# A change to a kernel

A Trainium2 kernel in raw Bass. Each change is traced through the code before it is run; then its result is given, and at the end why.

## The inputs

From the reference program:

~~~python
D_MODEL = 1024
BATCH = 1
SEQ = 256
DEPTH = 1
DEC_BATCH = 8
DEC_SEQ = 4
PAST_LEN = 256
PAGE_SIZE = 128
HEAD_DIM = 64
DSA_GROUPS = ((128, 1), (512, 4), (2048, 16))
DSA_HEADS = 4
DSA_BLOCK = 128
MOBA_HEADS = 4
MOBA_BLOCK = 256
MOBA_TOPK = 3
MOBA_Q_CHUNK = 64
ROT_DIM = HEAD_DIM // 4
ROPE_THETA = 500000.0
D_FF = -(-8 * D_MODEL // (3 * 256)) * 256
N_DSA_GROUPS = len(DSA_GROUPS)
DSA_WIDTH = N_DSA_GROUPS * DSA_HEADS * HEAD_DIM
DSA_OUT = DSA_HEADS * HEAD_DIM
MOBA_WIDTH = MOBA_HEADS * HEAD_DIM
W_IN_SPLITS = [DSA_WIDTH, 2 * DSA_WIDTH, 3 * DSA_WIDTH, 3 * DSA_WIDTH + MOBA_WIDTH,
               3 * DSA_WIDTH + 2 * MOBA_WIDTH, 3 * DSA_WIDTH + 3 * MOBA_WIDTH,
               3 * DSA_WIDTH + 3 * MOBA_WIDTH + D_MODEL]
W_IN_COLS = 3 * DSA_WIDTH + 3 * MOBA_WIDTH + 2 * D_MODEL
LN_EPS = 1e-5
ALPHA = (2 * DEPTH) ** 0.25
BETA = (8 * DEPTH) ** -0.25
kernel_name = "dilated_moba_gated_deepnorm_decoder_step"
_drawn_inputs = setup_inputs
def setup_inputs(seed: int = 0) -> dict:
    key = jax.random.key(seed)
    ks = jax.random.split(key, 24)
    f32 = jnp.float32
    nrm = lambda k, shape, s: jax.random.normal(k, shape, f32) * s
    n_pages = PAST_LEN // PAGE_SIZE
    n_used = DEC_BATCH * n_pages
    n_phys = n_used + max(1, n_used // 4)
    page_table = jax.random.permutation(ks[0], n_phys)[:n_used].reshape(DEC_BATCH, n_pages).astype(jnp.int32)
    lw = [min(w, PAST_LEN) for w, _ in DSA_GROUPS]
    return {
        'x_prompt': nrm(ks[1], (BATCH, SEQ, D_MODEL), 1.0),
        'x_sample': nrm(ks[2], (DEC_BATCH, DEC_SEQ, D_MODEL), 1.0),
        'cache_kv_a0': nrm(ks[3], (DEPTH, DEC_BATCH, lw[0], 2, DSA_HEADS, HEAD_DIM), 1.0),
        'cache_kv_a1': nrm(ks[4], (DEPTH, DEC_BATCH, lw[1], 2, DSA_HEADS, HEAD_DIM), 1.0),
        'cache_kv_a2': nrm(ks[5], (DEPTH, DEC_BATCH, lw[2], 2, DSA_HEADS, HEAD_DIM), 1.0),
        'cache_kv_b': nrm(ks[6], (DEPTH, n_phys, PAGE_SIZE, 2, MOBA_HEADS, HEAD_DIM), 1.0),
        'page_table': page_table,
        'c_prompt': nrm(ks[7], (BATCH, D_MODEL), 1.0),
        'c_sample': nrm(ks[8], (DEC_BATCH, D_MODEL), 1.0),
        'w_ada': nrm(ks[9], (DEPTH, D_MODEL, 6 * D_MODEL), 0.5 * D_MODEL ** -0.5),
        'b_ada': nrm(ks[10], (DEPTH, 6 * D_MODEL), 0.02),
        'w_in': nrm(ks[11], (DEPTH, D_MODEL, W_IN_COLS), D_MODEL ** -0.5),
        'w_pa': nrm(ks[12], (DEPTH, DSA_OUT, D_MODEL), DSA_OUT ** -0.5),
        'w_pb': nrm(ks[13], (DEPTH, MOBA_WIDTH, D_MODEL), MOBA_WIDTH ** -0.5),
        'w_o': nrm(ks[14], (DEPTH, D_MODEL, D_MODEL), BETA * D_MODEL ** -0.5),
        'ln1_g': 1.0 + nrm(ks[15], (DEPTH, D_MODEL), 0.02),
        'ln1_b': nrm(ks[16], (DEPTH, D_MODEL), 0.02),
        'w_up': nrm(ks[17], (DEPTH, D_MODEL, 2 * D_FF), D_MODEL ** -0.5),
        'w_down': nrm(ks[18], (DEPTH, D_FF, D_MODEL), BETA * D_FF ** -0.5),
        'ln2_g': 1.0 + nrm(ks[19], (DEPTH, D_MODEL), 0.02),
        'ln2_b': nrm(ks[20], (DEPTH, D_MODEL), 0.02),
    }
def setup_inputs(seed=0):
    import zlib
    import numpy as np
    out = dict(_drawn_inputs(seed))
    spreads = {}
    factors = {'cache_kv_b': 6.395, 'ln1_g': 7.707, 'ln1_b': 7.771, 'ln2_g': 8.014, 'ln2_b': 8.339}
    for name, (base, spread) in spreads.items():
        noise = np.random.default_rng([zlib.crc32(name.encode()), seed]).standard_normal(out[name].shape)
        drawn = base * np.exp(spread * noise) if base else spread * noise
        out[name] = __import__('jax').numpy.asarray(drawn.astype(out[name].dtype))
    for name, factor in factors.items():
        out[name] = (out[name] * factor).astype(out[name].dtype)
    return out
~~~

## The kernel

This version passes the check below. Parts that the changes do not touch are left out, as marked.

~~~python
import math
from contextlib import ExitStack
import concourse.bass as bass
from concourse import mybir
from concourse.alu_op_type import AluOpType as ALU
F32 = mybir.dt.float32
F32R = mybir.dt.float32r
ACT = mybir.ActivationFunctionType
D = 1024
KT = D // 128
PROMPT = 256
DEC_B, DEC_T = 8, 4
SAMPLE = DEC_B * DEC_T
TOK = PROMPT + SAMPLE
PAST = 256
PAGE = 128
N_PAGES = PAST // PAGE
E = 64
ROT = E // 4
THETA = 500000.0
D_FF = -(-8 * D // (3 * 256)) * 256
# ... lines 22 to 29 left out
RAW = 3
SPLIT = 4
N_ADA0 = 8
MIX0 = N_ADA0
GATE0 = MIX0 + 24
# ... lines 35 to 38 left out
UP0 = ADA2 + 2
# ... lines 40 to 67 left out
    b, _, t = row_of(np.arange(128))
# ... lines 69 to 82 left out
C_ID, C_ONE, C_ADA = 0, 128, 256
C_COS = C_ADA + 16
C_SIN = C_COS + TOK
C_MS = C_SIN + TOK
# ... lines 87 to 92 left out
C_SEL = C_SELM + 8
C_END = C_SEL + SAMPLE
def constants():
# ... lines 96 to 100 left out
    c[:, C_COS:C_COS + TOK], c[:, C_SIN:C_SIN + TOK] = ropetables()
    c[:, C_MS:C_MS + 832] = sample_mask()
# ... lines 103 to 106 left out
    c[:, C_MB0:C_MB0 + 128] = prompt_mask(0, 3)
    c[:, C_EPS] = EPS
    b, h, t = row_of(np.arange(128))
    c[:, C_SELM:C_SELM + 8] = (b // 4 * 4 + h)[:, None] == np.arange(8)[None, :]
# ... lines 111 to 121 stand in the diff
    return t[:, bass.ds(blk, 1), :].rearrange("p a t -> p (a t)")
ADA_FIRST = (0, 4, 1, 5, 2, 6, 3, 7)
def ada_chunk(n):
    if n < MIX0:
        return ADA_FIRST[n]
    if n < GATE0:
        return N_ADA0 + (n - MIX0) // 2 if (n - MIX0) % 2 else None
    if ADA1 <= n < PAB0:
        return 20 + n - ADA1
    if ADA2 <= n < UP0:
        return 22 + n - ADA2
    return None
# ... lines 134 to 137 left out
FIRST_HALF = [sum(n_halves(m) for m in range(n)) for n in range(DOWN0 + 13)]
N_ADA_BEFORE = [sum(ada_chunk(m) is not None for m in range(n)) for n in range(DOWN0 + 13)]
H_MIX, H_GATE, H_PAB, H_WO, H_UP, H_DOWN, H_END = (FIRST_HALF[n] for n in (MIX0, GATE0, PAB0, WO0, UP0, DOWN0, DOWN0 + 12))
# ... lines 141 to 144 left out
        self.sem, self.n = sem, 0
# ... lines 146 to 148 left out
def q_blk(g, hp):
    return 2 * g + hp if g < 3 else 18 + hp
def k_blk(g, hp):
    return 6 + 2 * g + hp if g < 3 else 20 + hp
# ... lines 153 to 156 left out
UNITS = [(0, t, (h,)) for t in (1, 0) for h in range(4)] + [(1, t, (h, h + 1)) for t in (1, 0) for h in (0, 2)]
N_UNITS = len(UNITS)
def rows_before(u):
    return sum(len(heads) for _, _, heads in UNITS[:u])
def keys_of(u):
    br, t, _ = UNITS[u]
# ... lines 163 to 165 left out
def build(nc, x_prompt, x_sample, cache_a, cache_rows, cache_b, page_table, c_prompt, c_sample, w_ada, b_ada, w_in,
# ... lines 167 to 171 left out
    def sb(name, shape, dt=F32, offset=None):
        size = 4
        for n in shape[1:]:
            size *= n
        if offset is None:
            offset = at[0]
            at[0] += (size + 31) // 32 * 32
        return nc.alloc_sbuf_tensor_at(name, list(shape), dt, offset=offset), offset
    xT, _ = sb("xT", [128, KT, TOK])
    act_hi, _ = sb("act_hi", [128, KT, TOK], F32R)
    act_lo, _ = sb("act_lo", [128, KT, TOK], F32R)
    raw, _ = sb("raw", [128, RAW, 2048])
    w_hi, _ = sb("w_hi", [128, SPLIT, 1024], F32R)
    w_lo, _ = sb("w_lo", [128, SPLIT, 1024], F32R)
# ... lines 186 to 196 stand in the diff
    c_z, _ = sb("c_z", [128, KT, 32])
    small, _ = sb("small", [128, 128])
    rows, _ = sb("rows", [64, 128])
    pages, _ = sb("pages", [1, DEC_B * N_PAGES], mybir.dt.int32)
    x_tok, _ = sb("x_tok", [128, 3, D], F32, o_tok)
# ... lines 202 to 207 stand in the diff
    oT_hi, _ = sb("oT_hi", [128, 4, TOK], F32R, o_kT)
    oT_lo, _ = sb("oT_lo", [128, 4, TOK], F32R, o_qz)
    assert 4 * TOK <= 2 * 832 and 4 * TOK <= 4 * 2 * 4 * 48
    f_hi, _ = sb("f_hi", [128, FT, TOK], F32R, o_qkvg)
    f_lo, _ = sb("f_lo", [128, FT, TOK], F32R, o_qkvg + FT * TOK * 4)
    assert o_qkvg + 2 * FT * TOK * 4 <= o_tok
    ln_rows, _ = sb("ln_rows", [128, 2, D], F32, o_tok)
    y_tok, _ = sb("y_tok", [128, 3, D], F32, o_tok + 2 * D * 4)
    silu_t, _ = sb("silu_t", [128, 2, TOK], F32, o_tmp)
    f_t, _ = sb("f_t", [128, 2, TOK], F32, o_tmp + 2 * TOK * 4)
    rstd, _ = sb("rstd", [128, TOK], F32, o_tmp + 4 * TOK * 4)
    h_t, _ = sb("h_t", [128, 2, TOK], F32, o_tmp + 5 * TOK * 4)
    k_early, _ = sb("k_early", [128, 6, 256], F32, o_qkvg + 24 * TOK * 4)
    k_late, _ = sb("k_late", [128, 6, 256], F32, o_tmp + 3 * 768 * 4)
    v_more, _ = sb("v_more", [128, 6, 256], F32, o_kT)
    o_masked, _ = sb("o_masked", [128, 2, 512], F32, o_qkvg + 8 * TOK * 4)
    gated, _ = sb("gated", [128, 4, TOK], F32, o_tmp)
    shift, _ = sb("shift", [128, TOK], F32, o_tmp)
    off_mean, _ = sb("off_mean", [128, TOK], F32, o_tmp + TOK * 4)
    off_sq, _ = sb("off_sq", [128, TOK], F32, o_tmp + 2 * TOK * 4)
    h2_t, _ = sb("h2_t", [128, KT, TOK], F32, o_qkvg + 16 * TOK * 4)
    rope_t, _ = sb("rope_t", [128, 2, TOK], F32, o_tmp)
    ctok, _ = sb("ctok", [9, D], F32, o_tmp)
    lnp, _ = sb("lnp", [128, 80])
    st6, _ = sb("st6", [128, 3, 4, 6])
    ident = cst[:, C_ID:C_ID + 128]
    ones = cst[:, C_ONE:C_ONE + 128]
    assert at[0] <= nc.sbuf_usable_end
    psum = nc.alloc_psum_tensor("psum", [128, 8, 512], F32)
    def sem(name):
        return nc.alloc_semaphore(name)
    const_in, x_in, c_in, rows_in, pages_in = sem("const_in"), sem("x_in"), sem("c_in"), sem("rows_in"), sem("pages_in")
    ln_rows_in = sem("ln_rows_in")
# ... lines 241 to 247 stand in the diff
    c_zero, c_ready, ada_used, first_in = sem("c_zero"), sem("c_ready"), sem("ada_used"), sem("first_in")
    x_ready_act, x_ready_dve = sem("x_ready_act"), sem("x_ready_dve")
    rows_ready = sem("rows_ready")
# ... lines 251 to 254 left out
    qz_zero, qz_ready = sem("qz_zero"), sem("qz_ready")
    tok_turned, v_tok, k_tok = sem("tok_turned"), sem("v_tok"), sem("k_tok")
    kt_turned, kt_x, kt_y, scored_s = sem("kt_turned"), sem("kt_x"), sem("kt_y"), sem("scored_s")
    max_s, exp_s, prob_s = sem("max_s"), sem("exp_s"), sem("prob_s")
    probT_turned, probT_s, pv_s = sem("probT_turned"), sem("probT_s"), sem("pv_s")
# ... lines 260 to 274 left out
    masks_in, new_keys = sem("masks_in"), sem("new_keys")
# ... lines 276 to 284 left out
    w_in_v = w_in.rearrange("(k p) n -> p k n", p=128)
# ... lines 286 to 291 left out
    def raw8(slot):
        return raw[:, slot, :].rearrange("p (k n) -> p k n", k=8)
    def raw_half(n_static_slot, hh, by_rows):
        if by_rows:
# ... lines 296 to 308 stand in the diff
        return t[:, slot, :].rearrange("p (k n) -> p k n", k=8)
    def split_hi(act, nb, slot4, rslot, hh, need, by_rows=False):
        if isinstance(nb, int) and nb == 0:
            act.wait_ge(first_in, 16)
        else:
            act.wait_ge(raw_in[rslot], need)
        if not isinstance(nb, int) or nb >= SPLIT:
            act.wait_ge(half_used, nb - SPLIT + 1)
        nc.scalar.activation(part(w_hi, slot4, by_rows), raw_half(rslot, hh, by_rows), ACT.Copy).then_inc(hi_ready, 1)
# ... lines 318 to 331 left out
    def hi_static(act, nb):
        if nb in ALL:
            _, s, r, hh, by, need = ALL[nb]
            split_hi(act, nb, s, r, hh, need, by)
    def lo_static(dve, nb):
        if nb in ALL:
            _, s, r, hh, by, need = ALL[nb]
            split_lo(dve, nb, s, r, hh, by)
    PAB_BANK = (0, 1, 6, 3)
    SHIFT_BLOCKS = 2
# ... lines 342 to 347 left out
    def _(sp):
        sp.dma_start(cst[:, 0:C_COS], const[:, 0:C_COS]).then_inc(const_in, 16)
        sp.dma_start(ctok[0:1, :], c_prompt).then_inc(c_in, 16)
        sp.dma_start(ctok[1:9, :], c_sample).then_inc(c_in, 16)
        def free_slot(n):
            m = n - RAW
            if m >= 0 and ada_chunk(m) is not None:
                sp.wait_ge(ada_used, N_ADA_BEFORE[m] + 1)
            elif m >= 0:
                sp.wait_ge(lo_ready, FIRST_HALF[m + 1])
        def load(n, slot, src, dst):
            free_slot(n)
            sp.dma_start(dst, src).then_inc(raw_in[slot], 16)
        def load_ada(n):
            a = ada_chunk(n)
            load(n, n % RAW, w_ada_v[:, :, 256 * a:256 * a + 256], raw8(n % RAW))
        for n in range(MIX0):
            load_ada(n)
            if n == 0:
                sp.dma_start(rows[0:48, :], b_ada.rearrange("a (j p) -> (a j) p", p=128)).then_inc(rows_in, 16)
                sp.dma_start(rows[48:56, :], ln1_g.rearrange("a (j p) -> (a j) p", p=128)).then_inc(rows_in, 16)
                sp.dma_start(rows[56:64, :], ln1_b.rearrange("a (j p) -> (a j) p", p=128)).then_inc(rows_in, 16)
# ... lines 370 to 397 stand in the diff
            elif n < ADA1:
                col = 3072 + 256 * (n - GATE0)
                load(n, n % RAW, w_in_v[:, :, col:col + 256], raw8(n % RAW))
            elif n < WO0:
                j = n - PAB0
                dst = raw[:, n % RAW, :].rearrange("p (k n) -> p k n", k=4)
                load(n, n % RAW, w_pa_v[:, :, 512 * j:512 * j + 512], dst[:, 0:2, :])
                sp.dma_start(dst[:, 2:4, :], w_pb_v[:, :, 512 * j:512 * j + 512]).then_inc(raw_in[n % RAW], 16)
            elif n < ADA2:
                j = n - WO0
                load(n, n % RAW, w_o_v[:, :, 256 * j:256 * j + 256], raw8(n % RAW))
            else:
# ... lines 410 to 439 stand in the diff
                n = UP0 + k
                col = sp.snap((i * 3 + k // 2) * 256 + (D_FF if k % 2 == 0 else 0))
                sp.wait_ge(lo_ready, i * 12 + (H_UP + 2 * (k - RAW + 1)))
                sp.sem_inc(sp_past, 1)
                sp.dma_start(raw8(n % RAW), w_up_v[:, :, bass.ds(col, 256)]).then_inc(raw_in[n % RAW], 16)
        for n in range(UP0 + 6 * UP_TRIPS, DOWN0):
            load_static(n)
        for n in range(DOWN0, DOWN0 + 12):
            c, hcol = (n - DOWN0) % 6, (n - DOWN0) // 6
            nk = min(4, FT - 4 * c)
            dst = raw[:, n % RAW, 0:512 * nk].rearrange("p (k n) -> p k n", k=nk)
            load(n, n % RAW, w_down_v[:, 4 * c:4 * c + nk, 512 * hcol:512 * hcol + 512], dst)
        def store_prompt(t, c0, done):
            sp.wait_ge(done, t + 1)
            sp.dma_start(y_prompt[0, 128 * t:128 * t + 128, c0:c0 + 512], y_tok[:, t, c0:c0 + 512]).then_inc(y_stored, 16)
        store_prompt(0, 512, y_done)
        store_prompt(0, 0, y_done_pool)
        store_prompt(1, 512, y_done)
        sp.wait_ge(y_done, 3)
# ... lines 459 to 465 stand in the diff
        nc.tensor.matmul(out, hi_l, lo_r, start=False, stop=False, skip_group_check=True)
        return nc.tensor.matmul(out, lo_l, hi_r, start=False, stop=stop, skip_group_check=True)
    def unit_mm(pe, nb, slot, bank, rhs_ready=None, before=0):
        pe.wait_ge(lo_ready, nb + 1)
        wh, wl = part(w_hi, slot, False), part(w_lo, slot, False)
        for k in range(KT):
            if rhs_ready is not None:
                pe.wait_ge(rhs_ready, before + k + 1)
            mm = mm3(psum[:, bank, 0:TOK], wh[:, k, :], wl[:, k, :], act_hi[:, k, :], act_lo[:, k, :], k == 0, k == KT - 1)
        mm.then_inc(half_used, 1)
    def ada_bank(i):
        return {20: 5, 21: 4, 22: 7, 23: 5}.get(i, 5 + i % 3)
    def ada_mm(pe, n):
        i, slot, bank = N_ADA_BEFORE[n], n % RAW, ada_bank(N_ADA_BEFORE[n])
        pe.wait_ge(raw_in[slot], raw_need(n, slot))
        if i >= 3:
            pe.wait_ge(ada_mod, i - 2)
        for k in range(KT):
            q = 32 * (k % 4)
            mm = nc.tensor.matmul(psum[q:q + 32, bank, 0:256], c_z[:, k, :], raw8(slot)[:, k, :], start=(k < 4), stop=(k >= 4),
                                  skip_group_check=True)
        mm.then_inc(ada_used, 1)
    def ada_turn(pe, i):
        pe.wait_ge(ada_row, i + 1)
        for hh in range(2):
            mm = nc.tensor.matmul(psum[:, ada_bank(i), 256 + 9 * hh:256 + 9 * hh + 9], rowbuf[:, i % 3, 128 * hh:128 * hh + 128],
# ... lines 492 to 496 left out
    def _(pe):
# ... lines 498 to 525 left out
        for c in range(MIX_N):
            for hh in range(2):
                u = 2 * c + hh
                if c >= 1:
                    pe.wait_ge(acc_free[hh], c)
# ... lines 531 to 534 left out
        for j in range(8):
            g, hp = j // 2, j % 2
            if j == 1:
                pe.wait_ge(acc_free[0], 12)
                pe.wait_ge(acc_free[1], 12)
            for kind in range(2):
                bank = 2 * (1 - j % 2) + kind
                if kind == 0:
                    pe.wait_ge(acc_free[hp], v_blk(g, hp) // 2 + 1)
                    if j >= 2:
                        pe.wait_ge(v_tok, j - 1)
                else:
                    pe.wait_ge(roped, k_blk(g, hp) + 1 if g < 3 else 15 + hp)
                    if j >= 2:
                        pe.wait_ge(k_tok, j - 1)
                blk = (v_blk if kind == 0 else k_blk)(g, hp)
                for t in range(2):
                    nc.tensor.transpose(psum[:, bank, 128 * t:128 * t + 128], qkvg[:, blk, 128 * t:128 * t + 128], ident)
                nc.tensor.transpose(psum[0:SAMPLE, bank, 256:384], qkvg[:, blk, PROMPT:TOK], ident).then_inc(tok_turned, 1)
# ... lines 554 to 592 stand in the diff
                mm = nc.tensor.transpose(psum[0:nc_, 4 + n // 4, 128 * (n % 4):128 * (n % 4) + 128],
# ... lines 594 to 614 stand in the diff
            if u >= 1:
                pe.wait_ge(maxed, rows_before(u))
            nk = 128 * (t + 1)
            for i, h in enumerate(heads):
                p0, c0 = E * (h % 2), 512 * i
                for g in ((0, 1, 2) if br == 0 else (3,)):
                    mm = nc.tensor.matmul(psum[:, 2 + c0 // 512, c0 % 512:c0 % 512 + nk],
                                          qkvg[p0:p0 + E, q_blk(g, h // 2), 128 * t:128 * t + 128],
                                          qkvg[p0:p0 + E, k_blk(g, h // 2), 0:nk], start=True, stop=True,
                                          skip_group_check=True)
                    c0 += nk
            mm.then_inc(scored, 1)
        def prompt_turn(u):
# ... lines 628 to 633 left out
            for n in range(cols_of(u) // 128):
                mm = nc.tensor.transpose(psum[:, 4 + n // 4, 128 * (n % 4):128 * (n % 4) + 128],
                                         prb[:, u % 2, 128 * n:128 * n + 128], ident)
            mm.then_inc(turned, 1)
        def prompt_values(u):
            br, t, heads = UNITS[u]
# ... lines 640 to 644 left out
            for i, h in enumerate(heads):
                for g in groups:
                    for kb in range(t + 1):
                        mm = nc.tensor.matmul(psum[:, 6, E * i:E * i + E], prbT[:, u % 2, 128 * n:128 * n + 128],
                                              tok[:, kb, 1, 256 * g + E * h:256 * g + E * h + E],
                                              start=(g == groups[0] and kb == 0), stop=(g == groups[-1] and kb == t),
                                              skip_group_check=True)
                        n += 1
            mm.then_inc(pv_done, 1)
        def outputs_turn(br):
            for f in range(2):
                for t in range(2):
                    mm = nc.tensor.transpose(psum[:, 3 - br, 256 * f + 128 * t:256 * f + 128 * t + 128],
                                             o_tokens[:, t, br, 128 * f:128 * f + 128], ident)
# ... lines 659 to 666 stand in the diff
                prompt_scores(s - 2)
            if 3 <= s < N_UNITS + 3:
# ... lines 669 to 678 stand in the diff
                outputs_turn(0)
        pe.wait_ge(masked_s, 2)
        for f in range(4):
            for half in range(2):
                mm = nc.tensor.matmul(psum[:, 7, SAMPLE * f:SAMPLE * f + SAMPLE], o_masked[:, half, 128 * f:128 * f + 128],
                                      cst[:, C_SEL:C_SEL + SAMPLE], start=(f == 0 and half == 0), stop=(half == 1),
                                      skip_group_check=True)
        mm.then_inc(sel_done, 1)
# ... lines 687 to 691 left out
        for h in range(4):
# ... lines 693 to 699 left out
            for m in range(4):
# ... lines 701 to 705 left out
                for k in range(2):
                    c = 512 * k + 128 * m
                    mm = mm3(psum[:, PAB_BANK[m], 0:TOK], wh[:, c:c + 128], wl[:, c:c + 128],
# ... lines 709 to 799 left out
    def _(act):
# ... lines 801 to 809 left out
        for i in range(N_ADA0):
            ada_rows(i)
            if i == 4:
                for j in range(2):
                    act.wait_ge(turned_x, j + 1)
                    nc.scalar.activation(xT[:, 4 * j:4 * j + 4, 0:128], psum[:, 1 + j, :].rearrange("p (k c) -> p k c", c=128),
                                         ACT.Copy).then_inc(x_ready_act, 1)
# ... lines 817 to 824 left out
        for c in range(MIX_N):
            for hh in range(2):
                nb = H_MIX + 2 * c + hh
                if c in ROPED:
                    act.wait_ge(half_used, nb + 1)
                    nc.scalar.activation(qkvg[:, 2 * c + hh, :], psum[:, hh, 0:TOK], ACT.Copy).then_inc(evicted, 1)
                if nb + AHEAD < H_GATE + 2:
                    hi_static(act, nb + AHEAD)
                if hh == 0:
                    ada_rows(N_ADA0 + c)
        for j in range(8):
            act.wait_ge(tok_turned, 2 * j + 1)
            bank = 2 * (1 - j % 2)
            nc.scalar.activation(tok[:, 0:2, 1, 128 * j:128 * j + 128],
# ... lines 839 to 853 stand in the diff
                                 accum_out=small[:, 6 + br:7 + br]).then_inc(exp_s, 1)
        def softmax_exp(u):
            if u >= 2:
# ... lines 857 to 864 left out
        def prbT_copy(u):
# ... lines 866 to 869 left out
            nc.scalar.activation(prbT[:, u % 2, 0:n], psum[:, 4, 0:n], ACT.Copy).then_inc(prbT_a, 1)
        def sigmoids(c0, c1):
            nc.scalar.activation(qkvg[:, c0:c1, :], qkvg[:, c0:c1, :], ACT.Sigmoid).then_inc(gate_ready, 1)
        for s in range(16):
            if s >= 14:
                act.wait_ge(acc_free[s % 2], (24 + s) // 2)
            act.wait_ge(half_used, H_GATE + s + 1)
# ... lines 877 to 881 left out
            if s == 2:
                for n0, n1, rows_n, turned_n in ((0, 3, 128, 1), (3, 4, 64, 1), (4, 6, 128, 2), (6, 8, SAMPLE, 2), (8, 10, SAMPLE, 3)):
                    act.wait_ge(probT_turned, turned_n)
                    c0 = 128 * (n0 % 4)
# ... lines 886 to 1008 left out
    def _(dve):
        V = nc.vector
# ... lines 1011 to 1075 left out
        for c in range(MIX_N):
            ru = 2 * ROPED.index(c) if c in ROPED else None
            for hh in range(2):
# ... lines 1079 to 1081 left out
                else:
                    dve.wait_ge(half_used, nb + 1)
                    V.tensor_copy(qkvg[:, 2 * c + hh, :], psum[:, hh, 0:TOK]).then_inc(acc_free[hh], 1)
# ... lines 1085 to 1094 left out
        for j in range(8):
            dve.wait_ge(tok_turned, 2 * j + 2)
            bank = 3 - 2 * (j % 2)
            V.tensor_copy(tok[:, 0:2, 0, 128 * j:128 * j + 128], psum[:, bank, 0:256].rearrange("p (t c) -> p t c", t=2))
            V.tensor_copy(tok[0:SAMPLE, 2, 0, 128 * j:128 * j + 128], psum[0:SAMPLE, bank, 256:384]).then_inc(k_tok, 1)
        dve.wait_ge(roped, 16)
        dve.wait_ge(qz_zero, 1)
        for g in range(4):
            for hp in range(2):
                for h2 in range(2):
                    dst = qz[E * h2:E * h2 + E, g, hp, :, :].rearrange("p q (s c) -> p q s c", c=16)
                    dst = dst[:, :, 0:3:2, 8 * hp + 4 * h2:8 * hp + 4 * h2 + 4]
                    src = qkvg[E * h2:E * h2 + E, q_blk(g, hp), PROMPT:TOK].rearrange("p (s q t) -> p q s t", s=2, t=4)
# ... lines 1108 to 1129 stand in the diff
            link(ins)
        link(V.tensor_tensor(small[:, 1:2], small[:, 0:1], small[:, 1:2], ALU.max))
        V.tensor_scalar(small[:, 4:5], small[:, 1:2], -SCALE, None, ALU.mult).then_inc(max_s, 1)
        V.tensor_scalar(small[:, 5:6], small[:, 2:3], -SCALE, None, ALU.mult).then_inc(max_s, 1)
        def softmax_max(u):
            br, t, heads = UNITS[u]
# ... lines 1136 to 1141 left out
            for i in range(len(heads)):
                r = rows_before(u) + i
                src = psum[:, 2:4, :].rearrange("p b c -> p (b c)")[:, 512 * i:512 * i + n]
# ... lines 1145 to 1154 left out
        def out_copy(u):
            br, t, heads = UNITS[u]
            r0, r1 = rows_before(u), rows_before(u + 1)
            dve.wait_ge(exped, r1)
            link(V.reciprocal(small[:, 96 + r0:96 + r1], small[:, 32 + r0:32 + r1]))
            dve.wait_ge(pv_done, u + 1)
            for i, h in enumerate(heads):
                ins = V.tensor_scalar(o_tokens[:, t, br, E * h:E * h + E], psum[:, 6, E * i:E * i + E],
# ... lines 1163 to 1169 stand in the diff
            for br in range(2):
                ins = V.tensor_tensor(o_masked[:, half, 256 * br:256 * br + 256].rearrange("p (j e) -> p j e", e=E),
                                      psum[:, 7, 256 * br:256 * br + 256].rearrange("p (j e) -> p j e", e=E), pick, ALU.mult)
            ins.then_inc(masked_s, 1)
        def oT_rest(br):
            dve.wait_ge(oT_h, 1 if br == 0 else 3)
            V.tensor_tensor(oT_lo[:, 2 * br:2 * br + 2, 0:PROMPT], psum[:, 3 - br, :].rearrange("p (k c) -> p k c", c=PROMPT),
                            oT_hi[:, 2 * br:2 * br + 2, 0:PROMPT].bitcast(F32), ALU.subtract).then_inc(oT_l, 1)
        for s in range(16):
            if H_GATE + s + AHEAD < H_PAB:
                lo_static(dve, H_GATE + s + AHEAD)
            if s == 1:
                dve.wait_ge(exp_s, 2)
                link(V.reciprocal(small[:, 10:12], small[:, 6:8]))
                for br, (c0, c1) in enumerate(((0, 544), (544, 832))):
                    V.tensor_scalar(s_prb[:, c0:c1], s_prb[:, c0:c1], small[:, 10 + br:11 + br], None, ALU.mult).then_inc(prob_s, 1)
# ... lines 1186 to 1351 left out
        def biased(t, c0, scaled):
            nt = 128 if t < 2 else SAMPLE
            dve.wait_ge(y_scaled, scaled)
            V.scalar_tensor_tensor(y_tok[0:nt, t, c0:D], y_tok[0:nt, t, c0:D], small[0:nt, 63 + t:64 + t],
                                   ln_rows[0:nt, 1, c0:D], ALU.mult, ALU.add).then_inc(y_done, 1)
# ... lines 1357 to 1361 left out
        biased(1, 512, 2)
        biased(2, 0, 4)
    @block.gpsimd
# ... lines 1365 to 1370 stand in the diff
        pool.wait_ge(tables_in, 16)
        with pool.Fori(0, 12) as i:
            cos_mult(i, i)
# ... lines 1374 to 1397 stand in the diff
        pool.wait_ge(shift_ready, 1)
        for m in SHIFT_ORDER:
            if m < 4:
# ... lines 1401 to 1412 left out
        def centre(m):
            x2 = xT[:, m:m + 2, 0:PROMPT]
            nc.gpsimd.tensor_tensor(x2, x2, off_mean[:, 0:PROMPT].unsqueeze(1).broadcast_to([128, 2, PROMPT]),
# ... lines 1416 to 1420 left out
        step(nc.gpsimd.tensor_tensor(hs4, hs4, by_batch(4), ALU.mult))
        nc.gpsimd.tensor_tensor(hs4, hs4, by_batch(3), ALU.add).then_inc(h2s_ready, 1)
        centre(6)
# ... lines 1424 to 1430 stand in the diff
            pool.wait_ge(half_used, b * 5 + H_UP)
            for g in range(3):
                pool.dma_start(kv_sample[g][bass.ds(b, 1), 0:BUF[g] - DEC_T, :],
                               cache_rows[g][bass.ds(b, 1), DEC_T:BUF[g], :]).then_inc(moved, 16)
# ... lines 1435 to 1447 left out
def kernel(**inputs):
# ... lines 1449 to 1458 left out
    const = nc.dram_tensor("in_const", (128, C_END), F32, kind="ExternalInput").ap()
# ... lines 1460 to 1472 left out
~~~

## The check

Each version is built for the chip and then run in the instruction-level simulator with its race detector on. The run must end, and the outputs must be finite and agree with the reference within bounds. A version can fail by a data race, a semaphore race, a deadlock, NaN or inf, wrong values, a read of memory that it has not written, or a refusal by the build. The simulator fills memory that was never written with NaN and refuses most reads of bytes that still belong to an earlier tile.

## Change 1, to the kernel above

~~~diff
--- before.py
+++ after.py
@@ -111,11 +111,13 @@
     c[:, C_SEL:C_SEL + SAMPLE] = (b * DEC_T + t)[:, None] == np.arange(SAMPLE)[None, :]
     return c
 S_PIECES = [(0, 128), (160, 128), (288, 128), (448, 64), (544, 128), (672, 128), (128, 32), (416, 32), (512, 32), (800, 32)]
-NEW_COL = [128, 416, 512, 800]
+KEY_COLS = [(0, 128, 2, 0), (128, 256, 2, 160), (384, 64, 3, 0), (448, 256, 3, 96)]
+NEW_AT = [(2, 128), (2, 416), (3, 64), (3, 352)]
+V_PLACE = [(0, 2), (1, 2), (4, 0), (5, 0), (6, 0), (0, 3), (1, 3), (4, 1)]
 SWAP = [(i + ROT // 2) % ROT if i < ROT else i for i in range(32)]
 KV_LOADS = 3 + N_PAGES
-KV_PLACES = 5
-N_POOL_STORES = 16
+KV_PLACES = 7
+N_POOL_STORES = 8
 def block_at(t, blk):
     if isinstance(blk, int):
         return t[:, blk, :]
@@ -186,11 +188,12 @@
     cst, _ = sb("cst", [128, C_END])
     qkvg, o_qkvg = sb("qkvg", [128, 32, TOK])
     kvin, _ = sb("kvin", [128, 2, 6, 256])
-    kT, o_kT = sb("kT", [128, 2, 832])
+    kT, o_kT = sb("kT", [128, 1664])
     qz, o_qz = sb("qz", [128, 4, 2, 4, 48])
     tok, o_tok = sb("tok", [128, 3, 2, 1024])
     tmp, o_tmp = sb("tmp", [128, 3840])
-    o_tokens, _ = sb("o_tokens", [128, 2, 2, 256])
+    o_tokens, o_otok = sb("o_tokens", [128, 2, 2, 256])
+    q_rows, _ = sb("q_rows", [128, 4, 2, 128], F32, o_otok)
     mod, _ = sb("mod", [128, 48, 9])
     rowbuf, _ = sb("rowbuf", [128, 3, 256])
     mod_t, _ = sb("mod_t", [128, 8, 9])
@@ -202,6 +205,10 @@
     s_msk, _ = sb("s_msk", [128, 832], F32, o_tmp)
     s_prb, _ = sb("s_prb", [128, 832], F32, o_tmp + 832 * 4)
     s_prbT, _ = sb("s_prbT", [128, 10, 128], F32, o_qz)
+    kc_a, _ = sb("kc_a", [128, 2, 704], F32, o_kT)
+    kc_b, _ = sb("kc_b", [128, 2, 704], F32, o_tmp)
+    newk, _ = sb("newk", [128, 2, 4, SAMPLE], F32, o_kT + 2 * 704 * 4)
+    assert 2 * 704 + 2 * 4 * SAMPLE <= 1664
     msk, _ = sb("msk", [128, 768], F32, o_tmp)
     prb, _ = sb("prb", [128, 2, 768], F32, o_tmp + 768 * 4)
     prbT, _ = sb("prbT", [128, 2, 768], F32, o_tmp + 3 * 768 * 4)
@@ -241,7 +248,7 @@
     raw_in = [sem(f"raw_in{i}") for i in range(RAW)]
     kv_in = [sem(f"kv_in{i}") for i in range(KV_PLACES)]
     tables_in, moved, masked_s, sel_done = (sem(n) for n in ("tables_in", "moved", "masked_s", "sel_done"))
-    stored, y_stored = sem("stored"), sem("y_stored")
+    stored_k, stored_v, y_stored = sem("stored_k"), sem("stored_v"), sem("y_stored")
     hi_ready, lo_ready, half_used = sem("hi_ready"), sem("lo_ready"), sem("half_used")
     acc_free = [sem("acc_free0"), sem("acc_free1")]
     turned_c, turned_rows, turned_x = sem("turned_c"), sem("turned_rows"), sem("turned_x")
@@ -296,13 +303,19 @@
             return raw[:, n_static_slot, 1024 * hh:1024 * hh + 1024]
         return raw8(n_static_slot)[:, :, 128 * hh:128 * hh + 128]
     def kv_place(b, kind):
-        if kind == 0:
-            return b % 4, b // 4
-        place = (0, 1, 4)[b % 3]
-        return place, b // 3 + (2 if place < 2 else 0)
-    def kv_tile(b, kind):
+        return (b % 4, b // 4) if kind == 0 else V_PLACE[b]
+    def kv_tiles(b, kind, tile, n=1):
         place, _ = kv_place(b, kind)
-        return kvin[:, place, :, :] if place < 2 else (k_early, k_late, v_more)[place - 2]
+        if place < 5:
+            t = kvin[:, place, :, :] if place < 2 else (k_early, k_late, v_more)[place - 2]
+            return t[:, tile:tile + n, :]
+        if tile < 4:
+            keys = tok[:, 2 * (place - 5), 0, :]
+        else:
+            keys, tile = tok[:, 1, 0, :], tile - 4 + 2 * (place - 5)
+        return keys[:, 256 * tile:256 * (tile + n)].rearrange("p (n c) -> p n c", n=n)
+    def keys_at(q):
+        return (kc_a if q < 2 else kc_b)[:, q % 2, :]
     def part(t, slot, by_rows):
         if by_rows:
             return t[:, slot, :]
@@ -370,28 +383,16 @@
             if n == 2:
                 sp.dma_start(x_tok[:, 0:2, :], x_prompt.rearrange("a (t p) d -> p (a t) d", p=128)).then_inc(x_in, 16)
                 sp.dma_start(x_tok[0:SAMPLE, 2, :], x_sample.rearrange("b t d -> (b t) d")).then_inc(x_in, 16)
-        for n in range(MIX0, GATE0):
-            c = (n - MIX0) // 2
-            if n == MIX0:
-                free_slot(n)
-                sp.dma_start(raw8(n % RAW)[:, :, 0:128], w_in_v[:, :, 0:128]).then_inc(first_in, 16)
-                sp.dma_start(raw8(n % RAW)[:, :, 128:256], w_in_v[:, :, 128:256]).then_inc(raw_in[n % RAW], 16)
-                sp.dma_start(cst[:, C_COS:C_MS], const[:, C_COS:C_MS]).then_inc(tables_in, 16)
-                sp.dma_start(pages[:], page_table.rearrange("b n -> (b n)").unsqueeze(0)).then_inc(pages_in, 16)
-            elif ada_chunk(n) is None:
-                load(n, n % RAW, w_in_v[:, :, 256 * c:256 * c + 256], raw8(n % RAW))
-            else:
-                load_ada(n)
-        sp.dma_start(cst[:, C_MS:C_END], const[:, C_MS:C_END]).then_inc(masks_in, 16)
         def load_kv(b, kind):
-            dst, s = kv_tile(b, kind), kv_in[kv_place(b, kind)[0]]
-            sp.dma_start(dst[:, 0, :], cache_a[0][b, :, kind, :]).then_inc(s, 16)
-            sp.dma_start(dst[:, 1:3, :], cache_a[1][b, :, kind, :].rearrange("(n p) c -> p n c", p=128)).then_inc(s, 16)
+            s = kv_in[kv_place(b, kind)[0]]
+            sp.dma_start(kv_tiles(b, kind, 0)[:, 0, :], cache_a[0][b, :, kind, :]).then_inc(s, 16)
+            sp.dma_start(kv_tiles(b, kind, 1, 2), cache_a[1][b, :, kind, :].rearrange("(n p) c -> p n c", p=128)).then_inc(s, 16)
             src = cache_a[2][b, :, kind, :].rearrange("(g r) c -> g r c", r=16)[:, 0:4, :]
-            sp.dma_start(dst[0:64, 5, :], src).then_inc(s, 16)
+            sp.dma_start(kv_tiles(b, kind, 5)[0:64, 0, :], src).then_inc(s, 16)
             for j in range(N_PAGES):
                 page = sp.value_load(pages[0:1, N_PAGES * b + j:N_PAGES * b + j + 1], min_val=0, max_val=cache_b.shape[0] - 1)
-                sp.dma_start(dst[:, 3 + j, :], cache_b[bass.ds(page, 1), :, kind, :].rearrange("a p c -> (a p) c")).then_inc(s, 16)
+                sp.dma_start(kv_tiles(b, kind, 3 + j)[:, 0, :],
+                             cache_b[bass.ds(page, 1), :, kind, :].rearrange("a p c -> (a p) c")).then_inc(s, 16)
         def load_static(n):
             if ada_chunk(n) is not None:
                 load_ada(n)
@@ -410,30 +411,47 @@
                 k = n - UP0
                 col = (k // 2) * 256 + (D_FF if k % 2 == 0 else 0)
                 load(n, n % RAW, w_up_v[:, :, col:col + 256], raw8(n % RAW))
-        sp.wait_ge(pages_in, 16)
+        for n in range(MIX0, GATE0):
+            c = (n - MIX0) // 2
+            if n == MIX0:
+                free_slot(n)
+                sp.dma_start(raw8(n % RAW)[:, :, 0:128], w_in_v[:, :, 0:128]).then_inc(first_in, 16)
+                sp.dma_start(raw8(n % RAW)[:, :, 128:256], w_in_v[:, :, 128:256]).then_inc(raw_in[n % RAW], 16)
+                sp.dma_start(cst[:, C_COS:C_MS], const[:, C_COS:C_MS]).then_inc(tables_in, 16)
+                sp.dma_start(pages[:], page_table.rearrange("b n -> (b n)").unsqueeze(0)).then_inc(pages_in, 16)
+            elif ada_chunk(n) is None:
+                load(n, n % RAW, w_in_v[:, :, 256 * c:256 * c + 256], raw8(n % RAW))
+            else:
+                load_ada(n)
+            if n == MIX0 + 9:
+                sp.dma_start(cst[:, C_MS:C_END], const[:, C_MS:C_END]).then_inc(masks_in, 16)
+                sp.wait_ge(pages_in, 16)
+            if n > MIX0 + 9 and n % 2 and (n - MIX0 - 11) // 2 < 4:
+                load_kv((n - MIX0 - 11) // 2, 0)
         load_static(GATE0)
-        for b in range(3):
-            load_kv(b, 0)
         load_static(GATE0 + 1)
-        for b in range(3, DEC_B):
-            if b >= 4:
-                sp.wait_ge(kt_turned, 2 * (b - 4) + 2)
+        for b in range(4, DEC_B):
+            sp.wait_ge(kt_turned, b + 1)
             load_kv(b, 0)
         load_static(GATE0 + 2)
         for b in range(2):
-            sp.wait_ge(kt_turned, 2 * (4 + b) + 2)
+            sp.wait_ge(kt_turned, 13 + b)
             load_kv(b, 1)
         load_static(GATE0 + 3)
+        sp.wait_ge(scored_s, 4)
+        load_kv(2, 1)
         load_static(GATE0 + 4)
+        sp.wait_ge(stored_k, 16 * N_POOL_STORES)
+        load_kv(3, 1)
         load_static(GATE0 + 5)
-        sp.wait_ge(scored_s, 2 * DEC_B)
-        load_kv(2, 1)
+        load_kv(4, 1)
         load_static(GATE0 + 6)
-        for b in range(3, DEC_B):
-            sp.wait_ge(pv_s, b - 2)
-            load_kv(b, 1)
-            load_static(GATE0 + 4 + b)
-        for n in range(GATE0 + 4 + DEC_B, UP0 + 6):
+        sp.wait_ge(pv_s, 1)
+        load_kv(5, 1)
+        load_static(GATE0 + 7)
+        load_kv(6, 1)
+        load_kv(7, 1)
+        for n in range(GATE0 + 8, UP0 + 6):
             load_static(n)
         with sp.Fori(1, UP_TRIPS) as i:
             for k in range(6):
@@ -459,7 +477,8 @@
         sp.dma_start(y_sample.rearrange("b t d -> (b t) d"), y_tok[0:SAMPLE, 2, :]).then_inc(y_stored, 16)
         store_prompt(1, 0, y_done_pool)
         sp.wait_ge(y_stored, 16 * 5)
-        sp.wait_ge(stored, 16 * N_POOL_STORES)
+        sp.wait_ge(stored_k, 16 * N_POOL_STORES)
+        sp.wait_ge(stored_v, 16 * N_POOL_STORES)
         sp.wait_ge(moved, 16 * 3 * DEC_B)
     def mm3(out, hi_l, lo_l, hi_r, lo_r, start, stop):
         nc.tensor.matmul(out, hi_l, hi_r, start=start, stop=False, skip_group_check=True)
@@ -554,39 +573,53 @@
         pe.wait_ge(ada_mod, N_ADA0 + MIX_N)
         pe.wait_ge(v_tok, 8)
         pe.wait_ge(k_tok, 8)
-        def keys_turn(idx):
-            b, hp = idx // 2, idx % 2
+        def keys_turn(i):
+            half, hp, q = i // 8, i // 4 % 2, i % 4
+            b = 4 * half + q
             if hp == 0:
                 place, before = kv_place(b, 0)
                 pe.wait_ge(kv_in[place], 16 * KV_LOADS * (before + 1))
-            if idx >= 2:
-                pe.wait_ge(kt_x, idx - 1)
-                pe.wait_ge(kt_y, idx - 1)
+            if i >= 2:
+                pe.wait_ge(kt_x, i - 1)
+                pe.wait_ge(kt_y, i - 1)
             for n, (tile, nr, _) in enumerate(kv_pieces()):
-                bank = 4 + 2 * hp + (n >= 3)
+                bank = 4 + 2 * (q % 2) + (n >= 3)
                 col = 128 * n if n < 3 else (0, 64, 192)[n - 3]
-                mm = nc.tensor.transpose(psum[:, bank, col:col + nr], kv_tile(b, 0)[0:nr, tile, 128 * hp:128 * hp + 128],
+                mm = nc.tensor.transpose(psum[:, bank, col:col + nr], kv_tiles(b, 0, tile)[0:nr, 0, 128 * hp:128 * hp + 128],
                                          cst[0:nr, 0:nr])
             mm.then_inc(kt_turned, 1)
-        def sample_scores(idx):
-            b, hp = idx // 2, idx % 2
-            pe.wait_ge(kt_x, idx + 1)
-            pe.wait_ge(kt_y, idx + 1)
-            r0, half = 32 * (b % 4), b // 4
-            if idx == 0:
+        def sample_scores(quad):
+            half, hp = quad // 2, quad % 2
+            pe.wait_ge(kt_x, 4 * quad + 4)
+            pe.wait_ge(kt_y, 4 * quad + 4)
+            if quad == 0:
                 pe.wait_ge(qz_ready, 1)
-                pe.wait_ge(new_keys, 8)
-            for g, (c0, n, bank, o0) in enumerate(((0, 160, 2, 0), (160, 288, 2, 160), (448, 96, 3, 0), (544, 288, 3, 96))):
-                w = qz[:, g, hp, b % 4, 16 * half:16 * half + 32]
-                mm = nc.tensor.matmul(psum[r0:r0 + 32, bank, o0:o0 + n], w, kT[:, hp, c0:c0 + n],
-                                      start=(half == 0 and hp == 0 and g in (0, 2)), stop=(half == 1 and hp == 1),
-                                      skip_group_check=True)
+            for g, (c0, n, bank, o0) in enumerate(KEY_COLS):
+                for q in range(4):
+                    mm = nc.tensor.matmul(psum[32 * q:32 * q + 32, bank, o0:o0 + n], qz[:, g, hp, q, 16 * half:16 * half + 32],
+                                          keys_at(q)[:, c0:c0 + n], start=(quad == 0 and g in (0, 2)), stop=(quad == 3),
+                                          skip_group_check=True)
             mm.then_inc(scored_s, 1)
-        for idx in range(2 * DEC_B + 1):
-            if idx < 2 * DEC_B:
-                keys_turn(idx)
-            if idx >= 1:
-                sample_scores(idx - 1)
+        def new_scores():
+            pe.wait_ge(new_keys, 24)
+            for g, (bank, o0) in enumerate(NEW_AT):
+                for hp in range(2):
+                    nc.tensor.matmul(psum[:, bank, o0:o0 + SAMPLE], q_rows[:, g, hp, :], newk[:, hp, g, :], start=False, stop=(hp == 1),
+                                     skip_group_check=True)
+        for i in range(6):
+            keys_turn(i)
+        sample_scores(0)
+        keys_turn(6)
+        keys_turn(7)
+        unit_mm(pe, H_GATE, 0, 0)
+        sample_scores(1)
+        for i in range(8, 14):
+            keys_turn(i)
+        sample_scores(2)
+        keys_turn(14)
+        keys_turn(15)
+        new_scores()
+        sample_scores(3)
         def sample_probs_turn():
             pe.wait_ge(prob_s, 2)
             for n, (c0, nc_) in enumerate(S_PIECES):
@@ -594,21 +627,21 @@
                                          s_prb[:, c0:c0 + nc_], ident)
                 if n in (3, 7, 9):
                     mm.then_inc(probT_turned, 1)
-        def sample_values(b):
-            q, half = b % 4, b // 4
-            if q == 0:
-                if half == 1:
-                    pe.wait_ge(masked_s, 1)
-                for g in range(4):
-                    nc.tensor.matmul(psum[:, 7, 256 * (g // 3):256 * (g // 3) + 256], s_prbT[0:SAMPLE, 6 + g, :],
-                                     tok[0:SAMPLE, 2, 1, 256 * g:256 * g + 256], start=(g == 0), stop=False,
-                                     skip_group_check=True)
-            place, before = kv_place(b, 1)
-            pe.wait_ge(kv_in[place], 16 * KV_LOADS * (before + 1))
+        def sample_values(half):
+            if half == 1:
+                pe.wait_ge(masked_s, 1)
+            for g in range(4):
+                nc.tensor.matmul(psum[:, 7, 256 * (g // 3):256 * (g // 3) + 256], s_prbT[0:SAMPLE, 6 + g, :],
+                                 tok[0:SAMPLE, 2, 1, 256 * g:256 * g + 256], start=(g == 0), stop=False,
+                                 skip_group_check=True)
+            for q in range(4):
+                place, before = kv_place(4 * half + q, 1)
+                pe.wait_ge(kv_in[place], 16 * KV_LOADS * (before + 1))
             for n, (tile, nr, br) in enumerate(((0, 128, 0), (1, 128, 0), (2, 128, 0), (5, 64, 0), (3, 128, 1), (4, 128, 1))):
-                mm = nc.tensor.matmul(psum[32 * q:32 * q + 32, 7, 256 * br:256 * br + 256],
-                                      s_prbT[0:nr, n, 32 * q:32 * q + 32], kv_tile(b, 1)[0:nr, tile, :],
-                                      start=False, stop=(q == 3), skip_group_check=True)
+                for q in range(4):
+                    mm = nc.tensor.matmul(psum[32 * q:32 * q + 32, 7, 256 * br:256 * br + 256],
+                                          s_prbT[0:nr, n, 32 * q:32 * q + 32], kv_tiles(4 * half + q, 1, tile)[0:nr, 0, :],
+                                          start=False, stop=(n == 5), skip_group_check=True)
             mm.then_inc(pv_s, 1)
         def prompt_scores(u):
             br, t, heads = UNITS[u]
@@ -659,8 +692,9 @@
             mm.then_inc(oT_turned, 1)
         for s in range(16):
             u = 24 + s
-            pe.wait_ge(acc_free[s % 2], u // 2)
-            unit_mm(pe, H_GATE + s, s % SPLIT, s % 2)
+            if s >= 1:
+                pe.wait_ge(acc_free[s % 2], u // 2)
+                unit_mm(pe, H_GATE + s, s % SPLIT, s % 2)
             if s == 2:
                 sample_probs_turn()
             if 2 <= s < N_UNITS + 2:
@@ -669,10 +703,8 @@
                 prompt_turn(s - 3)
             if 4 <= s < N_UNITS + 4:
                 prompt_values(s - 4)
-            if 5 <= s < 9:
-                sample_values(s - 5)
-            if 10 <= s < 14:
-                sample_values(s - 6)
+            if s in (8, 13):
+                sample_values(s // 13)
             if s == 14:
                 pe.wait_ge(o_ready, 8)
                 pe.wait_ge(maxed, 16)
@@ -839,15 +871,13 @@
                                  psum[:, bank, 0:256].rearrange("p (t c) -> p t c", t=2), ACT.Copy)
             nc.scalar.activation(tok[0:SAMPLE, 2, 1, 128 * j:128 * j + 128], psum[0:SAMPLE, bank, 256:384],
                                  ACT.Copy).then_inc(v_tok, 1)
-        for idx in range(2 * DEC_B):
-            b, hp = idx // 2, idx % 2
-            act.wait_ge(kt_turned, idx + 1)
-            if idx >= 2:
-                act.wait_ge(scored_s, idx - 1)
-            nc.scalar.activation(kT[:, hp, 0:128], psum[:, 4 + 2 * hp, 0:128], ACT.Copy)
-            nc.scalar.activation(kT[:, hp, 160:416], psum[:, 4 + 2 * hp, 128:384], ACT.Copy).then_inc(kt_x, 1)
-            if idx in (10, 12):
-                hi_static(act, H_GATE + idx // 2 - 3)
+        for i in range(16):
+            act.wait_ge(kt_turned, i + 1)
+            if i >= 4:
+                act.wait_ge(scored_s, i // 4)
+            nc.scalar.activation(keys_at(i % 4)[:, 0:384], psum[:, 4 + 2 * (i % 2), 0:384], ACT.Copy).then_inc(kt_x, 1)
+            if i in (5, 7):
+                hi_static(act, H_GATE + i // 2)
         for br, (c0, c1) in enumerate(((0, 544), (544, 832))):
             act.wait_ge(max_s, br + 1)
             nc.scalar.activation(s_prb[:, c0:c1], s_msk[:, c0:c1], ACT.Exp, bias=small[:, 4 + br:5 + br], scale=SCALE,
@@ -1108,22 +1138,20 @@
                     ins = V.tensor_copy(dst, src)
         ins.then_inc(qz_ready, 1)
         dve.wait_ge(masks_in, 16)
-        for idx in range(2 * DEC_B):
-            b, hp = idx // 2, idx % 2
-            dve.wait_ge(kt_turned, idx + 1)
-            if idx >= 2:
-                dve.wait_ge(scored_s, idx - 1)
-            V.tensor_copy(kT[:, hp, 448:512], psum[:, 5 + 2 * hp, 0:64])
-            V.tensor_copy(kT[:, hp, 544:800], psum[:, 5 + 2 * hp, 64:320]).then_inc(kt_y, 1)
-            if idx in (10, 12):
-                lo_static(dve, H_GATE + idx // 2 - 3)
-            if idx == 6:
+        for i in range(16):
+            dve.wait_ge(kt_turned, i + 1)
+            if i >= 4:
+                dve.wait_ge(scored_s, i // 4)
+            V.tensor_copy(keys_at(i % 4)[:, 384:704], psum[:, 5 + 2 * (i % 2), 0:320]).then_inc(kt_y, 1)
+            if i in (5, 7):
+                lo_static(dve, H_GATE + i // 2)
+            if i == 9:
                 dve.wait_ge(ada_mod, N_ADA0 + MIX_N)
                 gain, bias = (lnp[:, c:c + 8].unsqueeze(2).broadcast_to([128, 8, 9]) for c in (48, 56))
                 link(V.tensor_tensor(mod_t[:, :, :], mod[:, 32:40, :], bias, ALU.mult))
                 link(V.tensor_tensor(mod[:, 24:32, :], mod[:, 24:32, :], mod_t[:, :, :], ALU.add))
                 link(V.tensor_tensor(mod[:, 32:40, :], mod[:, 32:40, :], gain, ALU.mult))
-        dve.wait_ge(scored_s, 2 * DEC_B)
+        dve.wait_ge(scored_s, 4)
         for j, (c0, c1, bank, o0) in enumerate(((0, 448, 2, 0), (448, 544, 3, 0), (544, 832, 3, 96))):
             ins = V.tensor_tensor_reduce(s_msk[:, c0:c1], psum[:, bank, o0:o0 + c1 - c0], cst[:, C_MS + c0:C_MS + c1],
                                          1.0, -3.0e38, ALU.add, ALU.max, small[:, j:j + 1])
@@ -1163,7 +1191,7 @@
                                       small[:, 96 + r0 + i:97 + r0 + i], None, ALU.mult)
             ins.then_inc(o_ready, 1)
         def own_rows(half):
-            dve.wait_ge(pv_s, 4 * half + 4)
+            dve.wait_ge(pv_s, half + 1)
             if half == 0:
                 dve.wait_ge(scored, 8)
             pick = cst[:, C_SELM + 4 * half:C_SELM + 4 * half + 4].unsqueeze(2).broadcast_to([128, 4, E])
@@ -1365,6 +1393,7 @@
     def _(pool):
         nc.gpsimd.memset(c_z[:], 0.0).then_inc(c_zero, 1)
         nc.gpsimd.memset(qz[:], 0.0).then_inc(qz_zero, 1)
+        nc.gpsimd.memset(o_tokens[:], 0.0).then_inc(qz_zero, 1)
         def cos_mult(blk, ru):
             pool.wait_ge(evicted, ru + 1)
             nc.gpsimd.tensor_tensor(block_at(qkvg, blk), block_at(qkvg, blk), cst[:, C_COS:C_COS + TOK], ALU.mult).then_inc(cos_done, 1)
@@ -1374,24 +1403,29 @@
         for blk in range(18, 22):
             cos_mult(blk, blk - 6)
         pool.wait_ge(roped, 16)
+        pool.wait_ge(qz_zero, 2)
         for g in range(4):
             for hp in range(2):
-                nc.gpsimd.tensor_copy(kT[:, hp, NEW_COL[g]:NEW_COL[g] + SAMPLE], qkvg[:, k_blk(g, hp), PROMPT:TOK]).then_inc(new_keys, 1)
+                nc.gpsimd.tensor_copy(newk[:, hp, g, :], qkvg[:, k_blk(g, hp), PROMPT:TOK]).then_inc(new_keys, 1)
+        for h2 in range(2):
+            pool.wait_ge(new_keys, 8 * h2 + 8)
+            for g in range(4):
+                for hp in range(2):
+                    dst = q_rows[E * h2:E * h2 + E, g, hp, :].rearrange("p (q s c) -> p q s c", s=2, c=16)
+                    src = qkvg[E * h2:E * h2 + E, q_blk(g, hp), PROMPT:TOK].rearrange("p (s q t) -> p q s t", s=2, t=4)
+                    nc.gpsimd.tensor_copy(dst[:, :, :, 8 * hp + 4 * h2:8 * hp + 4 * h2 + 4], src).then_inc(new_keys, 1)
+        pool.wait_ge(new_keys, 24)
         nc.gpsimd.tensor_scalar(xT[:], xT[:], ALPHA, None, ALU.mult).then_inc(x_scaled, 1)
-        pool.wait_ge(scored_s, 2 * DEC_B)
-        pool.wait_ge(k_tok, 8)
-        pool.wait_ge(v_tok, 8)
-        for kind in range(2):
+        for kind, turned_to, done in ((0, k_tok, stored_k), (1, v_tok, stored_v)):
+            pool.wait_ge(turned_to, 8)
             for g in range(4):
                 lo = PROMPT - (min(WIN[g], PROMPT) if g < 3 else PROMPT)
                 cols = slice(256 * g, 256 * g + 256)
                 dst = kv_prompt[g].rearrange("(t p) s c -> p t s c", p=128)
-                pool.dma_start(dst[:, :, kind, :], tok[:, lo // 128:2, kind, cols]).then_inc(stored, 16)
-        for kind in range(2):
-            for g in range(4):
+                pool.dma_start(dst[:, :, kind, :], tok[:, lo // 128:2, kind, cols]).then_inc(done, 16)
                 dst = kv_sample[g][:, (BUF[g] - DEC_T if g < 3 else 0):, 256 * kind:256 * kind + 256]
                 src = tok[0:SAMPLE, 2, kind, 256 * g:256 * g + 256]
-                pool.dma_start(dst, src).then_inc(stored, 16)
+                pool.dma_start(dst, src).then_inc(done, 16)
         for m in range(KT):
             pool.wait_ge(gated_ready, 8 * (m // 4) + 4 + m % 4 + 1)
             nc.gpsimd.tensor_tensor(qkvg[:, m, :], qkvg[:, m, :], gated[:, m % 4, :], ALU.add).then_inc(merged, 1)
@@ -1424,7 +1458,8 @@
         pool.wait_ge(centred, 2)
         pool.wait_ge(h2_ready, KT)
         nc.gpsimd.tensor_tensor(xT[:], xT[:], rstd[:].unsqueeze(1).broadcast_to([128, KT, TOK]), ALU.mult).then_inc(x1_scaled, 1)
-        pool.wait_ge(stored, 16 * N_POOL_STORES)
+        pool.wait_ge(stored_k, 16 * N_POOL_STORES)
+        pool.wait_ge(stored_v, 16 * N_POOL_STORES)
         pool.dma_start(ln_rows[:, 0, :], ln2_g.broadcast_to([128, D])).then_inc(ln_rows_in, 16)
         pool.dma_start(ln_rows[:, 1, :], ln2_b.broadcast_to([128, D])).then_inc(ln_rows_in, 16)
         with pool.Fori(0, DEC_B) as b:
~~~

### Trace

1. Hunks in order.
- Constants: KEY_COLS, NEW_AT and V_PLACE appear; KV_PLACES becomes 7, N_POOL_STORES 8.
- Buffers: kT becomes flat 1664; q_rows aliases o_tokens; kc_a and newk lie at o_kT, kc_b at o_tmp.
- Semaphores: `stored` splits into stored_k and stored_v.
- kv_tiles adds places 5 and 6 inside tok's K rows.
- SP: K loads 0..3 move into the mix loop; the V loads get new waits.
- PE: key turns are grouped in quads, new_scores is added, unit_mm(H_GATE) moves up, sample_values runs per half.
- ACT and DVE: key copies go to keys_at.
- Pool: an o_tokens memset, newk and q_rows copies, reordered stores, no scored_s wait.

2. Sizes. The old kT held 2*832 = 1664 floats, so there is no growth. kc_a takes floats 0..1407 and newk 1408..1663, exactly 1664. q_rows is 4*2*128 = 1024 floats, as is o_tokens. kc_b takes 0..1407 of tmp, while k_late starts at 2304. These are disjoint.

3. Columns. The turned pieces fill bank 4 or 6, columns 0..383, and bank 5 or 7, columns 0..319. ACT copies `0:384` and DVE `384:704`. KEY_COLS reads 0..127, 128..383, 384..447 and 448..703, landing in bank 2 at 0 and 160 and in bank 3 at 0 and 96. NEW_AT fills bank 2 at 128..159 and 416..447, and bank 3 at 64..95 and 352..383. The DVE reduce reads bank 2 0..447, bank 3 0..95 and bank 3 96..383. Every column is covered, and S_PIECES' new-key columns 128, 416, 512 and 800 correspond.

4. Do the written bits give right sums? Quad 0 starts g=0 (bank 2) and g=2 (bank 3) for each q. The Trainium skill's PSUM page says the start clears the whole bank in the written quadrant, so after four q all quadrants are clear. g=1 and g=3 then overwrite. new_scores with start=False overwrites at hp=0 and adds at hp=1. unit_mm starts only in bank 0. The sums hold.

5. Is q_rows the same row order as qz? The half 0 window has data in columns 0..15 and zeros in 16..31; half 1 takes qz 16..47, zeros then data. So the row is 32q + 16s + 8hp + 4h2 + t. q_rows uses "(q s c)" with c at 8hp+4h2, and source "(s q t)" with batch 4s+q. They agree. Entries of the other head must be zero: the memset of o_tokens covers all 1024 floats, and `pool.wait_ge(qz_zero, 2)` precedes the copies. DVE waits only for qz_zero 1, met by the first memset on the same engine, which clears qz. No hole.

6. Can new_keys be met too early? Eight newk copies plus 8 + 8 q_rows copies give 24, and PE waits 24. The total is exact. The copies are SBUF to SBUF on Pool with at most three free dims, no PSUM operand.

7. Key turn progress.
- i=0..5: turn 5 waits for kt_x 4, copies 0..3, which need no score.
- ACT i=4 waits scored_s 1. PE issues sample_scores(0) after turn 5; it needs kt_x 4, kt_y 4 and qz_ready 1. Turn 6 needs kt_x 5, turn 7 needs 6, both then reachable.
- ACT i=5 copies first, then hi_static(H_GATE+2), whose raw chunk GATE0+1 is issued before SP's first kt_turned wait.
- Middle: turns 8..13 need scored_s 2 for copies 8..11; sample_scores(1) is issued before. Copy 12 needs scored_s 3; turn 13 needs kt_x 12, copies 0..11.
- Last: turn 15 needs kt_x 14, after scored_s 3; sample_scores(3) needs kt_x 16.
No cycle appears.

8. Is a key buffer overwritten while read? Copy i writes keys_at(i%4) after scored_s i//4, so copy 4 follows quad 0 and copy 12 follows quad 2. PSUM bank reuse is at distance two, with waits kt_x and kt_y i-1. i%2 equals q%2, so the copies read the bank PE wrote.

9. Could rope_t (tmp 0..575) still be in use when ACT writes kc_b at i=2? The turn for j=7 waits roped 15+1 = 16, so roping is finished before keys_turn. s_msk and s_prb reuse kc_b's bytes only after DVE's scored_s 4. ACT's exp follows max_s. Ordered.

10. SP's K loads. Odd n = 19, 21, 23, 25 load b = 0..3; pages_in is awaited at n = 17. Places 2 and 3 are qkvg blocks 24 to 29.3 and tmp 2304..3839; mix writes blocks 0..23, and the printed earlier tmp aliases (ctok 0..1023, rope_t) are below 2304. Direct uses of tmp in lines left out cannot be seen. Load b=4 waits kt_turned 5, which is i=4, hp=1 of b=0; b=7 waits 8. V0 waits 13 (i=12, b=4 hp=1), V1 waits 14. Each is exact.

11. V loads. V2 goes to v_more, floats 0..1535 over kc_a and part of newk, after scored_s 4. new_scores is before sample_scores(3), and the tensor page says matmuls complete in program order, so newk's readers are finished. V3 and V4 use tok: place 5 takes t=0 columns 0..1023 and t=1 0..511; place 6 takes t=2 and t=1 512..1023, all kind 0. prompt_values reads kind 1 only. The remaining reader of kind 0 is the store DMA: four groups times two is 8, so stored_k 128 means all have landed. The stores themselves waited k_tok 8. V5, V6 and V7 reuse places 0, 1 and 4 after pv_s 1, when half 0 is finished.

12. kv_in counts. Place 0 takes K0, K4, V0, V5: waits 80, 160, 240, 320. Place 4 takes V2 and V7: 80, 160. Places 5 and 6 reach 80. Each later load is gated behind the earlier wait's consumer, so no wait can be met by a foreign increment.

13. Does SP's pv_s 1 wait starve the gate loop? It comes after GATE0+6, halves 12 and 13. PE issues sample_values(0) at s=8, whose unit uses half 8 of GATE0+4. GATE0+7 holds halves 14 and 15. The value of AHEAD is left out; H_GATE+2 and +3 being split in the key loop fits 4, so the stall could fall at ACT/DVE s=10, past what PE s=8 needs. V3's stored_k depends only on Pool, which depends on roped, the memsets and k_tok. No cycle.

14. Early unit_mm(H_GATE) writes bank 0. Turns j=1 onward waited acc_free[0] 12; v_tok 8 and k_tok 8 are awaited before the key turns, so bank 0 is drained. Keys use banks 4..7, scores 2 and 3. The loop skips s=0, so half_used counts once.

15. sample_values: the g=0 start clears bank 7 in all quadrants, g=3 overwrites columns 256..511, and later matmuls add. n=3 uses 64 rows of tile 5, matching the load of 64. pv_s reaches 1 and 2, and own_rows waits half+1. Half 1's start follows masked_s 1. V7's last read at s=13 precedes outputs_turn(0) at s=14, hence oT_hi.

16. Removing Pool's scored_s wait: the stores read tok, covered by k_tok and v_tok. ln_rows over tok comes after both stored waits and h2_ready, downstream of the values. o_tokens is first written by out_copy after pv_done, behind new_scores on PE.

17. Weighing: no fault was found. The riskiest access is V3 and V4 landing in tok's K rows, closed by `sp.wait_ge(stored_k, 16 * N_POOL_STORES)`; next is q_rows in o_tokens, closed by qz_zero 2 and new_keys 24. A residual risk is an unseen user of tmp or of the new aliases. The forecast is a pass.

Verdict before the run: it passes the check (chance of passing: 83 in 100).

### Result

The version read memory that it had not written, or went out of bounds.

~~~text
RuntimeError: Attempt to read data for sbuf tensor q_rows_63 (id: 20) accessed memory that's potentially conflicting with
  - o_tokens_62 (line 181, 
~~~

## Trying a fix

The message refuses a read made through `q_rows_63`: some bytes it touches still belong to `o_tokens_62`; it is cut after "line 181". Change 1 lays `q_rows` at `o_otok`, but clears it with `nc.gpsimd.memset(o_tokens[:], 0.0)`. The Pool copies then write through `q_rows` only 4 of every 16 columns in partitions 0..63 for each pair of head halves, and another 4 in partitions 64..127. The remaining zeros were never written as `q_rows`, yet `new_scores` reads all 128 columns of each `q_rows[:, g, hp, :]`. Step 5 counted the floats and the order, not the owner. The zeros have to be written through the name that reads them. The memset is the place: both names span 1024 floats, and `qz_zero` already orders it. Other printed new aliases, `kc_a`, `kc_b` and `newk`, are written through their own names.

~~~diff
--- before.py
+++ after.py
@@ -1394,5 +1394,5 @@
         nc.gpsimd.memset(c_z[:], 0.0).then_inc(c_zero, 1)
         nc.gpsimd.memset(qz[:], 0.0).then_inc(qz_zero, 1)
-        nc.gpsimd.memset(o_tokens[:], 0.0).then_inc(qz_zero, 1)
+        nc.gpsimd.memset(q_rows[:], 0.0).then_inc(qz_zero, 1)
         def cos_mult(blk, ru):
             pool.wait_ge(evicted, ru + 1)
~~~

The memset makes all 1024 floats belong to `q_rows` before the copies fill their columns, so `new_scores` reads only `q_rows` bytes. Counts and space stay the same. `o_tokens` loses its memset, but `out_copy` writes every branch, token tile and head before `outputs_turn` reads them. The main risk is a second fault that the early stop hid, in left-out uses of `tmp`, `qkvg` or the semaphores; that leaves a pass likely. Chance of passing: 83 in 100.

The patched version passed the check.

The pass confirms that the owner of the zeros under `q_rows` was the fault, and the check found no second one behind it; the patched version was not run on a chip. The patch only quiets the check: address, zeros, engine and increment stay the same. It gives up no overlap and no part of the change. The forecast's risk from left-out uses of `tmp`, `qkvg` and the semaphores was a guess.

## Why change 1 failed

By the stated check, most reads of bytes that still belong to an earlier tile are refused, whatever they hold. Before the change the sample scores read `qz`, whose zeros `nc.gpsimd.memset(qz[:], 0.0)` writes under that name.

By the code, a chip would find zeros in both versions. `pool.wait_ge(qz_zero, 2)` orders memset before copies, and `pe.wait_ge(new_keys, 24)` orders copies before the matmuls. Only the checker objects.

The trace in hindsight. Step 5 went wrong. It quoted the decisive write and closed on address: "the memset of o_tokens covers all 1024 floats". It had already noted that entries of the other head must be zero. Counting, for each `g` and `hp`, the 32 columns that the copies write in a partition against the 128 read by `q_rows[:, g, hp, :]` would have shown before the run that the rest depends on the memset's name.

Step 16 is also false where it says that `o_tokens` is first written by `out_copy`; the Pool memset writes it earlier, as step 5 itself says. In the patched version the statement holds.

Step 17 named `q_rows` in `o_tokens` as a risk but closed it with `qz_zero` 2 and `new_keys` 24. Those order the accesses and say nothing of which name owns the bytes. The sizes in step 2, the key columns in step 3, the K loads in step 10 and the `kv_in` counts in step 12 agree with the code.

To carry over. When a change lays a new tensor over another's address and fills it only in part, check that every byte read under the new name was also written under that name. An initialising memset through the old name does not satisfy this checker, even when waits order it correctly.
